# A change to a kernel

A Trainium2 kernel in Tile. Each change is traced through the code before it is run; then its result is given, and at the end why.

## The inputs

From the reference program:

~~~python
D_MODEL = 2048
BATCH = 1
SEQ = 256
DEPTH = 1
MEM_LEN = 256
CONV_DIM = D_MODEL // 2
CONV_KERNEL = 31
SCONV_DIM = D_MODEL // 2
SCONV_KERNEL = 3
XATTN_DIM = D_MODEL // 2
XATTN_HEADS = 4
XATTN_HEAD_DIM = XATTN_DIM // XATTN_HEADS
N_BRANCH = 3
D_FF = 4 * D_MODEL
EPS = 1e-6
IN_SIZES = (CONV_DIM, CONV_DIM, SCONV_DIM, SCONV_DIM, SCONV_DIM, XATTN_DIM, N_BRANCH * D_MODEL)
IN_DIM = int(sum(IN_SIZES))
IN_SPLITS = tuple(int(v) for v in np.cumsum(IN_SIZES)[:-1])
kernel_name = "hybrid_conformer_shortconv_memxattn_block"
_drawn_inputs = setup_inputs
def setup_inputs(seed: int = 0) -> dict:
    key = jax.random.key(seed)
    ks = jax.random.split(key, 24)
    f32 = jnp.float32
    def nrm(k, shape, scale):
        return jax.random.normal(k, shape, f32) * scale
    def gain(k, shape):
        return 1.0 + 0.02 * jax.random.normal(k, shape, f32)
    L, D = DEPTH, D_MODEL
    return {
        "x": nrm(ks[0], (BATCH, SEQ, D), 1.0),
        "mem": nrm(ks[1], (BATCH, MEM_LEN, D), 1.0),
        "g_mix_pre": gain(ks[2], (L, D)),
        "w_in": nrm(ks[3], (L, D, IN_DIM), D ** -0.5),
        "conv_a_w": nrm(ks[4], (L, CONV_KERNEL, CONV_DIM), CONV_KERNEL ** -0.5),
        "conv_a_b": nrm(ks[5], (L, CONV_DIM), 0.02),
        "ln_a_g": gain(ks[6], (L, CONV_DIM)),
        "ln_a_b": nrm(ks[7], (L, CONV_DIM), 0.02),
        "w_a_out": nrm(ks[8], (L, CONV_DIM, D), CONV_DIM ** -0.5),
        "conv_b_w": nrm(ks[9], (L, SCONV_KERNEL, SCONV_DIM), SCONV_KERNEL ** -0.5),
        "w_b_out": nrm(ks[10], (L, SCONV_DIM, D), SCONV_DIM ** -0.5),
        "g_mem": gain(ks[11], (L, D)),
        "w_kv": nrm(ks[12], (L, D, 2 * XATTN_DIM), D ** -0.5),
        "w_x_out": nrm(ks[13], (L, XATTN_DIM, D), XATTN_DIM ** -0.5),
        "w_o": nrm(ks[14], (L, D, D), D ** -0.5),
        "g_mix_post": gain(ks[15], (L, D)),
        "g_mlp_pre": gain(ks[16], (L, D)),
        "w_up": nrm(ks[17], (L, D, D_FF), D ** -0.5),
        "w_down": nrm(ks[18], (L, D_FF, D), D_FF ** -0.5),
        "g_mlp_post": gain(ks[19], (L, D)),
    }
def setup_inputs(seed=0):
    import zlib
    import numpy as np
    out = dict(_drawn_inputs(seed))
    spreads = {}
    factors = {'conv_a_b': 3.23,
     'ln_a_g': 28.102,
     'ln_a_b': 30.125,
     'g_mem': 8.0,
     'g_mix_post': 3.691,
     'g_mlp_pre': 13.712,
     'g_mlp_post': 18.513}
    for name, (base, spread) in spreads.items():
        noise = np.random.default_rng([zlib.crc32(name.encode()), seed]).standard_normal(out[name].shape)
        drawn = base * np.exp(spread * noise) if base else spread * noise
        out[name] = __import__('jax').numpy.asarray(drawn.astype(out[name].dtype))
    for name, factor in factors.items():
        out[name] = (out[name] * factor).astype(out[name].dtype)
    return out
~~~

## The kernel

This version passes the check below.

~~~python
from contextlib import ExitStack
import concourse.bass as bass
import concourse.tile as tile
from concourse import mybir
from concourse.masks import make_identity
from concourse._compat import with_exitstack
F32 = mybir.dt.float32
F32R = mybir.dt.float32r
BF16 = mybir.dt.bfloat16
AF = mybir.ActivationFunctionType
ALU = mybir.AluOpType
AX = mybir.AxisListType
P = 128
D = 2048
T = 256
KD = D // P
CH = 1024
NH = 4
HD = 256
FF = 8192
EPS = 1e-6
KA = 31
KB = 3
NC5 = 512
QS = HD ** -0.5
C_AV, C_AG, C_SB, C_SC, C_SX, C_Q, C_G = 0, 1024, 2048, 3072, 4096, 5120, 6144
V_MIX, V_MEM, V_MLP = 0, 16, 32
V_CAB, V_LNG, V_LNB = 48, 56, 64
V_CBW = 72
V_CAW = 96
V_N = 96 + KA * 8
TAPS = 3
X_PAIRS = ((0, 8), (1, 9), (2, 10))
GATES = ((0, 3), (2, 3), (0, 3))
O_PAIRS = ((0, 4), (1, 5), (2, 6))
D_PAIRS = ((0, 4), (1, 5))
TQ = ((0, 0), (1, 0), (0, 1), (1, 1))
LOOK = 4
PRIO = 400
RAW = 6
@with_exitstack
def tile_hybrid_block(ctx, tc, x, head, xT, mem, memT, vecs, w_in, w_a_out, w_b_out, w_kv, w_x_out, w_o,
                      g_mix_post, w_up, w_down, g_mlp_post, out):
    nc = tc.nc
    const = ctx.enter_context(tc.tile_pool(name="const", bufs=1))
    wp = ctx.enter_context(tc.tile_pool(name="wp", bufs=2))
    big = ctx.enter_context(tc.tile_pool(name="big", bufs=13))
    sm = ctx.enter_context(tc.tile_pool(name="sm", bufs=2))
    dram = ctx.enter_context(tc.tile_pool(name="dram", bufs=1, space=bass.MemoryType.DRAM))
    ps = ctx.enter_context(tc.tile_pool(name="ps", bufs=8, space=bass.MemoryType.PSUM))
    uid = [0]
    def name(p):
        uid[0] += 1
        return f"{p}_{uid[0]}"
    def bank():
        return ps.tile([P, 512], F32, tag="bank", name=name("bank"))
    def t8(shape, dt=F32):
        return big.tile(shape, dt, tag="t8", name=name("t8"))
    def t1k(cols=T, bufs=6):
        return sm.tile([P, cols], F32, tag=f"t{cols}", name=name("s"), bufs=bufs)
    def tiny(cols, bufs=12):
        return sm.tile([P, cols], F32, tag=f"tiny{cols}", name=name("y"), bufs=bufs)
    def mm(o, a, b, start, stop):
        nc.tensor.matmul(o, a, b, start=start, stop=stop)
    units = []
    ready = []
    pace = [None]
    def plan(w, row0, col0, nk=KD, sizes=None, gain=None):
        k = 0
        got = []
        for s in sizes or [2] * (nk // 2):
            units.append((w, row0 + k * P, col0, s, None if gain is None else gain + k))
            got.append((len(units) - 1, k, s))
            k += s
        return got
    def plan_rows(w, row0, col0, nk, pairs=(), lead=2, hold=0):
        taken = [k for p in pairs for k in p]
        rows = [("row", k, None) for k in range(nk) if k not in taken]
        parts = [(4 * j + at, what, k, j) for j, (k0, k1) in enumerate(pairs)
                 for what, k, at in (("first", k0, 0), ("second", k1, 1), ("outer", k0, 4.5), ("inner", k0, 6.5))]
        parts = [p[1:] for p in sorted(parts)]
        order, among = rows[:lead], rows[lead:-1]
        for n, p in enumerate(parts):
            while n >= hold and among and (len(among) - 0.5) * (len(parts) - hold) >= (len(rows) - 1 - lead) * (len(parts) - n):
                order.append(among.pop(0))
            order.append(p)
        got = []
        for what, k, j in order + among + rows[-1:]:
            units.append((w, row0 + k * P, col0, (what, j), None))
            got.append((what, k, j, len(units) - 1))
        return got, pairs
    held = {}
    def row_tiles():
        return (wp.tile([P, 2, NC5], F32R, tag="wh", name=name("wh"), bufs=5),
                wp.tile([P, 2, NC5], F32R, tag="wl", name=name("wl"), bufs=5))
    def fetch_row(w, r0, c0, what, j):
        part = slice(0, 2)
        if what == "inner":
            raw = held.pop(("first", j))
            del held["second", j]
        else:
            raw = wp.tile([P, 2, NC5], F32, tag="raw", name=name("raw"), bufs=RAW)
        if what == "outer":
            a, b = held["first", j], held["second", j]
            nc.vector.tensor_tensor(raw[:, 0], a[:, 1], b[:, 0], ALU.add)
            nc.vector.tensor_tensor(raw[:, 1], raw[:, 0], b[:, 1], ALU.add)
        elif what != "inner":
            nc.sync.dma_start(raw, w[r0:r0 + P, c0:c0 + 2 * NC5].rearrange("p (c n) -> p c n", c=2))
            held[what, j] = raw
            if what == "first":
                part = slice(1, 2)
        h, l = row_tiles()
        nc.scalar.copy(h[:, part], raw[:, part])
        pace[0] = nc.vector.tensor_tensor(l[:, part], raw[:, part], h[:, part].bitcast(F32), ALU.subtract).ins
        if what == "first":
            nc.gpsimd.dma_start(raw[:, 1], raw[:, 0], accum_op=ALU.add)
        elif what == "second":
            nc.gpsimd.dma_start(held["first", j][:, 0], raw[:, 0], accum_op=ALU.add)
        ready.append([(h[:, q], l[:, q]) for q in range(2)])
    def fetch_next():
        w, r0, c0, s, gain = units[len(ready)]
        if isinstance(s, tuple):
            return fetch_row(w, r0, c0, *s)
        raw = wp.tile([P, s, NC5], F32, tag="raw", name=name("raw"), bufs=RAW)
        nc.sync.dma_start(raw, w[r0:r0 + s * P, c0:c0 + NC5].rearrange("(k p) n -> p k n", p=P))
        h = wp.tile([P, s, NC5], F32R, tag="wh", name=name("wh"), bufs=5)
        l = wp.tile([P, s, NC5], F32R, tag="wl", name=name("wl"), bufs=5)
        if gain is None:
            nc.scalar.copy(h, raw)
            pace[0] = nc.vector.tensor_tensor(l, raw, h.bitcast(F32), ALU.subtract).ins
        else:
            for j in range(s):
                g = vec[:, gain + j:gain + j + 1]
                nc.scalar.mul(h[:, j, :], raw[:, j, :], g)
                pace[0] = nc.vector.scalar_tensor_tensor(l[:, j, :], raw[:, j, :], g, h[:, j, :].bitcast(F32),
                                                         ALU.mult, ALU.subtract).ins
        parts = [(h[:, j, :], l[:, j, :]) for j in range(s)]
        ready.append(parts)
    def fetch(upto):
        with tc.high_priority(offset=PRIO):
            while len(ready) <= min(upto, len(units) - 1):
                fetch_next()
    taps = []
    steps = []
    def between(ntaps=TAPS):
        if steps:
            steps.pop(0)()
        with tc.issue_after(pace[0]):
            for _ in range(min(ntaps, len(taps))):
                taps.pop(0)()
    def soon():
        return tc.high_priority(offset=2 * PRIO)
    def drain():
        while steps:
            steps.pop(0)()
    def in_unit(u):
        fetch(u + LOOK)
        return ready[u]
    def mm_channels(acc, k0, nk, parts, act, low_first, ts=None):
        lo = 0 if ts is None else ts.start
        both = [b.rearrange("p (h t) -> p h t", h=2) for b in acc]
        both = both if ts is None else [b[:, :, ts] for b in both]
        acts = [act(k0 + j) if ts is None else act(k0 + j)[:, :, ts] for j in range(len(parts))]
        def high():
            for j, (wh, wl) in enumerate(parts):
                for c in range(4):
                    mm(both[c], wh[:, c * P:(c + 1) * P], acts[j], k0 + j == 0 and lo == 0, k0 + j == nk - 1)
        def low():
            for j, (wh, wl) in enumerate(parts):
                for c in range(4):
                    mm(both[c][:, 0], wl[:, c * P:(c + 1) * P], acts[j][:, 0], False, False)
        for part in (low, high) if low_first else (high, low):
            part()
    def channels_first(group, act, nk=KD, late=None):
        acc = [bank() for _ in range(4)]
        turn = {u: (len(group) - n) % 2 == 1 for n, (u, k0, s) in enumerate(group)}
        turn[group[0][0]] = False
        lists = [group]
        if late is not None:
            lag = len(late) // 2
            lists = [group[lag:]]
            for t in range(2):
                for u, k0, s in group[:lag]:
                    w = in_unit(u)
                    mm_channels(acc, k0, nk, w, act, turn[u], slice(t * P, (t + 1) * P))
                    late.pop(0)()
        for u, k0, s in lists[0]:
            w = in_unit(u)
            mm_channels(acc, k0, nk, w, act, turn[u])
            if (k0 + s) % 4 == 0:
                between()
        return acc
    def mm_tokens(b, t, k, nk, wh, wl, a, cs=slice(0, NC5)):
        ts = slice(t * P, (t + 1) * P)
        b = b[:, :cs.stop - cs.start]
        mm(b, a[:, 0, ts], wh[:, cs], k == 0, False)
        mm(b, a[:, 0, ts], wl[:, cs], False, False)
        mm(b, a[:, 1, ts], wh[:, cs], False, k == nk - 1)
    def tokens_first(group, act, nk=KD, late=None, fine=False):
        acc = [bank() for _ in range(3 if fine else 2)]
        parts = [[(acc[0], slice(0, NC5))], [(acc[1], slice(0, NC5))]]
        if fine:
            parts[1] = [(acc[1], slice(0, T)), (acc[2], slice(T, NC5))]
        def do(group, t, parts):
            for u, k0, s in group:
                w = in_unit(u)
                for j in range(s):
                    for b, cs in parts:
                        mm_tokens(b, t, k0 + j, nk, *w[j], act(k0 + j), cs)
        for unit in group if late is None else group[:-4]:
            u, k0, s = unit
            w = in_unit(u)
            for j in range(s):
                for t in range(2):
                    for b, cs in parts[t]:
                        mm_tokens(b, t, k0 + j, nk, *w[j], act(k0 + j), cs)
            if (k0 + s) % 4 == 0:
                between()
        if late is not None:
            for t in range(2):
                do(group[-4:-2], t, parts[t])
                late.pop(0)(acc)
                for part in parts[t]:
                    do(group[-2:], t, [part])
                    late.pop(0)(acc)
        return acc
    def block(rows, act, forms=None, gathered=None):
        todo = []
        rows, pairs = rows
        def tile_of(k, t):
            return lambda: [act(k)[:, i, t * P:(t + 1) * P] for i in range(2)]
        def form(j, i):
            return lambda: [f[:, j, i, :] for f in forms]
        for what, k, j, u in rows:
            if what == "row":
                todo += [(u, f"C{t + 1}{2 - q}", tile_of(k, t), q) for t, q in TQ]
            elif what == "first":
                todo.append((u, "P1", tile_of(k, 0), 1))
            elif what == "second":
                todo += [(u, "C11", tile_of(k, 0), 1), (u, "C12", form(j, 3), 0)]
            elif what == "outer":
                todo += [(u, "P6", form(j, 1), 0), (u, "C21", tile_of(pairs[j][1], 1), 1)]
            else:
                todo += [(u, "Q5", form(j, 0), 1), (u, "P7", form(j, 2), 0)]
        todo[:8] = sorted(todo[:8], key=lambda x: x[1])
        last = {x[1]: i for i, x in enumerate(todo)}
        end = max((i for c, i in last.items() if c[0] != "C"), default=None)
        acc = {}
        for i, (u, c, a, q) in enumerate(todo):
            wh, wl = in_unit(u)[q]
            ah, al = a()
            first = c not in acc
            if first:
                acc[c] = bank()
            mm(acc[c], ah, wh, first, False)
            mm(acc[c], ah, wl, False, False)
            mm(acc[c], al, wh, False, i == last[c])
            if i == end:
                with soon():
                    gathered(acc)
            if i % 8 == 7:
                between()
        return acc
    def t512():
        return sm.tile([P, NC5], F32, tag="u512", name=name("u"), bufs=3)
    def gather(acc, sums):
        p1, u2 = sums(0, 1), t512()
        nc.scalar.copy(p1, acc["P1"])
        nc.vector.tensor_tensor(u2, acc["P6"], p1, ALU.add)
        nc.vector.tensor_tensor(sums(1, 1), acc["P7"], u2, ALU.add)
        nc.vector.tensor_tensor(sums(0, 0), acc["Q5"], u2, ALU.subtract)
        nc.vector.tensor_tensor(sums(1, 0), acc["Q5"], sums(1, 1), ALU.subtract)
    def gather_add(acc, sums):
        p1, u3 = t512(), t512()
        nc.scalar.copy(p1, acc["P1"])
        nc.vector.tensor_tensor(sums(0, 1), acc["P1"], sums(0, 1), ALU.add)
        nc.vector.tensor_tensor(p1, acc["P6"], p1, ALU.add)
        nc.vector.tensor_tensor(u3, acc["P7"], p1, ALU.add)
        nc.vector.tensor_tensor(p1, acc["Q5"], p1, ALU.subtract)
        nc.vector.tensor_tensor(sums(1, 1), sums(1, 1), u3, ALU.add)
        nc.vector.tensor_tensor(u3, acc["Q5"], u3, ALU.subtract)
        nc.vector.tensor_tensor(sums(0, 0), sums(0, 0), p1, ALU.add)
        nc.vector.tensor_tensor(sums(1, 0), sums(1, 0), u3, ALU.add)
    def halves(b, dst):
        t = t1k()
        nc.scalar.copy(t, b[:, T:])
        nc.vector.tensor_tensor(dst, b[:, :T], t, ALU.add)
    def split(src, dst_h, dst_l):
        nc.scalar.copy(dst_h, src)
        nc.vector.tensor_tensor(dst_l, src, dst_h.bitcast(F32), ALU.subtract)
    def pair(tiles):
        return lambda k: tiles[k // 4][:, k % 4]
    g_gate, g_y, g_up, g_dn = {}, {}, {}, {}
    g_q = [plan(w_in, 0, C_Q + i * NC5, sizes=[1, 1] + [2] * 7 if i == 0 else None) for i in range(2)]
    g_k, g_v, g_ag, g_av = [None] * 2, [None] * 2, [None] * 2, [None] * 2
    def plan_conformer(i):
        g_ag[i] = plan(w_in, 0, C_AG + i * NC5)
        g_av[i] = plan(w_in, 0, C_AV + i * NC5)
    plan_conformer(0)
    plan_conformer(1)
    for i in range(2):
        g_k[i] = plan(w_kv, 0, i * NC5)
        g_v[i] = plan(w_kv, 0, CH + i * NC5)
    def lagged(b, w):
        for n in range(2):
            g_gate[b, n] = plan_rows(w_in, 0, C_G + b * D + n * 2 * NC5, KD, X_PAIRS[:GATES[b][n]])
            g_y[b, n] = plan_rows(w, 0, n * 2 * NC5, 8)
    g_sc, g_sx, g_sb = [], [], []
    lagged(2, w_x_out)
    for i in range(2):
        g_sc.append(plan(w_in, 0, C_SC + i * NC5))
        g_sx.append(plan(w_in, 0, C_SX + i * NC5))
        g_sb.append(plan(w_in, 0, C_SB + i * NC5))
    lagged(1, w_b_out)
    lagged(0, w_a_out)
    g_o = [plan_rows(w_o, 0, 0, KD, O_PAIRS, hold=5), None] + [plan(w_o, 0, n * NC5) for n in (2, 3)]
    for blk in range(4):
        for g in range(4):
            g_up[blk, g] = plan(w_up, 0, blk * D + g * NC5, gain=V_MLP)
        for n in range(2):
            if blk < 3 or n == 0:
                g_dn[blk, n] = plan_rows(w_down, blk * D, n * 2 * NC5, KD, D_PAIRS, lead=4)
    for n in (2, 3):
        g_dn[3, n] = plan(w_down, 3 * D, n * NC5)
    vec = const.tile([P, V_N], F32, name="vec")
    ones = const.tile([P, P], F32, name="ones")
    nc.vector.memset(ones, 1.0)
    warm = const.tile([P, 1], F32, name="warm")
    nc.scalar.activation(warm, ones[:, 0:1], AF.Square)
    raws = {}
    def load_T(src, goff, tiles, k0, n):
        if src is head:
            both = t8([P, 1 + T])
            nc.sync.dma_start(both, head)
            raw = both[:, 1:].rearrange("p (k t) -> p k t", k=1)
        else:
            raw = t8([P, n, T])
            nc.sync.dma_start(raw, src[k0 * P:(k0 + n) * P, :].rearrange("(k p) t -> p k t", p=P))
        raws.setdefault(goff, []).append(raw)
        if k0 % 4 == 0:
            tiles.append(t8([P, 4, 2, T], F32R))
        for j in range(n):
            k = k0 + j
            g = both[:, 0:1] if src is head else vec[:, goff + k:goff + k + 1]
            hl = tiles[k // 4][:, k % 4]
            nc.scalar.mul(hl[:, 0, :], raw[:, j, :], g)
            nc.vector.scalar_tensor_tensor(hl[:, 1, :], raw[:, j, :], g, hl[:, 0, :].bitcast(F32),
                                           ALU.mult, ALU.subtract)
    xt, mt = [], []
    load_T(head, V_MIX, xt, 0, 1)
    fetch_next()
    nc.sync.dma_start(vec[:, :V_CAB], vecs[:, :V_CAB])
    fetch_next()
    for k0, n, nf in ((1, 3, 1), (4, 4, 2), (8, 4, 2), (12, 4, 2)):
        load_T(xT, V_MIX, xt, k0, n)
        for _ in range(nf):
            fetch_next()
    xg, mg = pair(xt), pair(mt)
    nc.sync.dma_start(vec[:, V_CAB:], vecs[:, V_CAB:])
    ident = const.tile([P, P], F32, name="ident")
    make_identity(nc, ident)
    mhalf = const.tile([P, 2], F32, name="mhalf")
    nc.gpsimd.memset(mhalf, -0.5)
    mean = [None]
    def rsqrt_mean(ssq, n, cols=2):
        v = tiny(cols)
        mean[0] = nc.vector.tensor_scalar(v, ssq, 1.0 / n, EPS, ALU.mult, ALU.add).ins
        r = tiny(cols)
        nc.gpsimd.tensor_tensor(r, v, mhalf[:, :cols], ALU.pow)
        return r
    def over_partitions(r, dst):
        b = bank()
        for t in range(2):
            dg = t1k(P, bufs=2)
            nc.vector.tensor_scalar(dg, ident, r[:, t:t + 1], None, ALU.mult)
            mm(b[:, t * P:(t + 1) * P], ones, dg, t == 0, t == 1)
        nc.vector.tensor_copy(dst, b[:, :T])
    def square_sum(goff, j, acc):
        raw = raws[goff][j]
        nc.scalar.activation(raw, raw, AF.Square)
        d = t1k() if j else acc
        nc.vector.tensor_reduce(d, raw.rearrange("p k t -> p t k"), AX.X, ALU.add)
        if j:
            nc.vector.tensor_tensor(acc, acc, d, ALU.add)
    def token_rsqrt(acc, n):
        b = bank()
        for t in range(2):
            mm(b[:, t:t + 1], acc[:, t * P:(t + 1) * P], ones[:, 0:1], t == 0, t == 1)
        return rsqrt_mean(b[:, 0:2], n)
    qt, kt, vt, oT, r_of = [None] * 2, [None] * 2, [None] * 2, [None] * 2, {}
    rx_bc = const.tile([P, T], F32, name="rx_bc")
    rm_bc = const.tile([P, T], F32, name="rm_bc")
    qsc = const.tile([P, 2], F32, name="qsc")
    nqsc = const.tile([P, 2], F32, name="nqsc")
    def queries(i, banks):
        qt[i] = t8([P, 4, 2, T], F32R)
        for c, b in enumerate(banks):
            s = t1k()
            halves(b, s)
            split(s, qt[i][:, c, 0, :], qt[i][:, c, 1, :])
    def keys(i, banks):
        kt[i] = t8([P, 4, 2, T], F32R)
        for c, b in enumerate(banks):
            s = t1k()
            halves(b, s)
            s2 = t1k()
            nc.vector.tensor_tensor(s2, s, rm_bc, ALU.mult)
            split(s2, kt[i][:, c, 0, :], kt[i][:, c, 1, :])
    def values(i, banks):
        vt[i] = v = t8([P, 2, 2, NC5], F32R)
        rm = r_of["m"]
        for m_, b in enumerate(banks):
            nc.scalar.mul(v[:, m_, 0, :], b, rm[:, m_:m_ + 1])
            nc.vector.scalar_tensor_tensor(v[:, m_, 1, :], b, rm[:, m_:m_ + 1], v[:, m_, 0, :].bitcast(F32),
                                           ALU.mult, ALU.subtract)
    def stats_x():
        r_of["x"] = rx = token_rsqrt(rx_bc, D)
        nc.vector.tensor_scalar(qsc, rx, QS, None, ALU.mult)
        nc.vector.tensor_scalar(nqsc, rx, -QS, None, ALU.mult)
    def stats_m():
        r_of["m"] = token_rsqrt(rm_bc, D)
    def attention(i, hd):
        st = {}
        def scores():
            sc = bank()
            for t in range(2):
                ts = slice(t * P, (t + 1) * P)
                o = sc[:, t * T:(t + 1) * T]
                for c in range(2):
                    q, kk = qt[i][:, 2 * hd + c], kt[i][:, 2 * hd + c]
                    mm(o, q[:, 0, ts], kk[:, 0], t == 0 and c == 0, False)
                    mm(o, q[:, 0, ts], kk[:, 1], False, False)
                    mm(o, q[:, 1, ts], kk[:, 0], False, t == 1 and c == 1)
            mx = tiny(2)
            nc.vector.tensor_reduce(mx, sc.rearrange("p (t m) -> p t m", t=2), AX.X, ALU.max)
            nb = tiny(2)
            nc.vector.tensor_tensor(nb, mx, nqsc, ALU.mult)
            st["pr"] = pr = t1k(2 * T, bufs=2)
            z = tiny(2)
            for t in range(2):
                nc.scalar.activation(pr[:, t * T:(t + 1) * T], sc[:, t * T:(t + 1) * T], AF.Exp,
                                     bias=nb[:, t:t + 1], scale=qsc[:, t:t + 1], accum_out=z[:, t:t + 1])
            rz = tiny(2)
            nc.vector.reciprocal(rz, z)
            for t in range(2):
                nc.vector.tensor_scalar(pr[:, t * T:(t + 1) * T], pr[:, t * T:(t + 1) * T], rz[:, t:t + 1], None,
                                        ALU.mult)
        def turn():
            pT = bank()
            for t in range(2):
                for m_ in range(2):
                    nc.tensor.transpose(pT[:, m_ * T + t * P:m_ * T + (t + 1) * P],
                                        st["pr"][:, t * T + m_ * P:t * T + (m_ + 1) * P], ident)
            st["pt"] = pt = sm.tile([P, 2, 2, T], F32R, tag="pt", name=name("pt"), bufs=1)
            split(pT.rearrange("p (m t) -> p m t", m=2), pt[:, :, 0, :], pt[:, :, 1, :])
        def mix():
            pt, v = st["pt"], vt[i]
            if hd == 0:
                oT[i] = t8([P, 4, 2, T], F32R)
            banks = []
            for c in range(2):
                b = bank()
                cs = slice((2 * hd + c) * P, (2 * hd + c + 1) * P)
                mm(b, v[:, 0, 0, cs], pt[:, 0], True, False)
                mm(b[:, :T], v[:, 0, 1, cs], pt[:, 0, 0], False, False)
                mm(b[:, :T], v[:, 1, 1, cs], pt[:, 1, 0], False, False)
                mm(b, v[:, 1, 0, cs], pt[:, 1], False, True)
                banks.append(b)
            for c, b in enumerate(banks):
                s = t1k()
                halves(b, s)
                split(s, oT[i][:, 2 * hd + c, 0, :], oT[i][:, 2 * hd + c, 1, :])
        return scores, turn, mix
    a_pad = big.tile([P, 8, KA - 1 + T], F32, tag="apad", name="a_pad", bufs=1)
    nc.gpsimd.memset(a_pad[:, :, 0:KA - 1], 0.0)
    conv = t8([P, 8, T])
    def tap(c, k):
        w = vec[:, V_CAW + k * 8 + c:V_CAW + k * 8 + c + 1]
        src = a_pad[:, c, k:k + T]
        if k == 0:
            nc.vector.tensor_scalar(conv[:, c, :], src, w, vec[:, V_CAB + c:V_CAB + c + 1], ALU.mult, ALU.add)
        else:
            nc.vector.scalar_tensor_tensor(conv[:, c, :], src, w, conv[:, c, :], ALU.mult, ALU.add)
    def conformer_in(i):
        sg = t8([P, 4, T])
        for c, b in enumerate(channels_first(g_ag[i], xg)):
            s = t1k()
            halves(b, s)
            nc.vector.tensor_tensor(s, s, rx_bc, ALU.mult)
            nc.scalar.activation(s, s, AF.Sigmoid)
            nc.vector.tensor_tensor(sg[:, c, :], s, rx_bc, ALU.mult)
        for c, b in enumerate(channels_first(g_av[i], xg)):
            s = t1k()
            halves(b, s)
            nc.vector.tensor_tensor(a_pad[:, i * 4 + c, KA - 1:], s, sg[:, c, :], ALU.mult)
        taps.extend(lambda c=c, k=k: tap(c, k) for k in range(KA) for c in range(4 * i, 4 * i + 4))
    def mem_part(k):
        load_T(memT, V_MEM, mt, 4 * k, 4)
    def sq_x(*parts):
        for j in parts:
            square_sum(V_MIX, j, rx_bc)
    def sq_m(j):
        square_sum(V_MEM, j, rm_bc)
    queries(0, channels_first(g_q[0], xg))
    steps += [lambda: sq_x(0, 1), lambda: sq_x(2, 3), lambda: sq_x(4), stats_x, lambda: over_partitions(r_of["x"], rx_bc),
              lambda: mem_part(0), lambda: mem_part(1), lambda: mem_part(2), lambda: mem_part(3),
              lambda: sq_m(0), lambda: sq_m(1), lambda: sq_m(2), lambda: sq_m(3), stats_m,
              lambda: over_partitions(r_of["m"], rm_bc)]
    queries(1, channels_first(g_q[1], xg))
    conformer_in(0)
    conformer_in(1)
    drain()
    keys(0, channels_first(g_k[0], mg))
    values(0, tokens_first(g_v[0], mg))
    a0, a1 = attention(0, 0), attention(0, 1)
    steps += [lambda: None, a0[0], a1[0], a0[1], a0[2], a1[1], a1[2]]
    keys(1, channels_first(g_k[1], mg))
    values(1, tokens_first(g_v[1], mg))
    drain()
    a0, a1 = attention(1, 0), attention(1, 1)
    steps += [lambda: None, a0[0], a1[0], a0[1], a0[2], a1[1], a1[2]]
    m = [None, None]
    def quarter_sums(tiles, pairs, into):
        n = len(pairs)
        f = t8([P, n, 4, P])
        both = t8([P, 2, n, T])
        for i in range(2):
            k = pairs[0][i]
            hl = tiles[k // 4][:, k % 4:k % 4 + n]
            nc.vector.tensor_tensor(both[:, i], hl[:, :, 0, :].bitcast(F32), hl[:, :, 1, :].bitcast(F32), ALU.add)
        a11, a21, a12, a22 = (both[:, i, :, t * P:(t + 1) * P] for i in range(2) for t in range(2))
        nc.vector.tensor_tensor(f[:, :, 0, :], a21, a22, ALU.subtract)
        nc.vector.tensor_tensor(f[:, :, 1, :], f[:, :, 0, :], a11, ALU.subtract)
        nc.vector.tensor_tensor(f[:, :, 2, :], a11, a21, ALU.subtract)
        nc.vector.tensor_tensor(f[:, :, 3, :], a12, f[:, :, 1, :], ALU.add)
        fh, fl = t8([P, n, 4, P], F32R), t8([P, n, 4, P], F32R)
        split(f, fh, fl)
        into.extend([fh, fl])
    xf, of = [], []
    def gates(b, n):
        s = t8([P, 2, 2, NC5])
        acc = block(g_gate[b, n], xg, xf, lambda acc: gather(acc, lambda t, q: s[:, t, q, :]))
        with soon():
            for t, q in TQ:
                src = acc[f"C{t + 1}{2 - q}"]
                if GATES[b][n]:
                    nc.vector.tensor_tensor(s[:, t, q, :], src, s[:, t, q, :], ALU.add)
                    src = s[:, t, q, :]
                nc.scalar.activation(s[:, t, q, :], src, AF.Sigmoid, scale=r_of["x"][:, t:t + 1])
        return s
    def out_of(b, n, act, s):
        acc = block(g_y[b, n], act)
        if b == 2:
            m[n] = t8([P, 2, 2, NC5])
        for t, q in TQ:
            y, mn, sn = acc[f"C{t + 1}{2 - q}"], m[n][:, q, t, :], s[:, t, q, :]
            if b == 2:
                nc.vector.tensor_tensor(mn, y, sn, ALU.mult)
            else:
                nc.vector.tensor_tensor(sn, y, sn, ALU.mult)
                nc.vector.tensor_tensor(mn, mn, sn, ALU.add)
    def branch(b, act, behind=lambda n: None, amid=lambda n: None):
        for n in range(2):
            s = gates(b, n)
            if n == 0:
                drain()
            amid(n)
            out_of(b, n, act, s)
            behind(2 * n)
            behind(2 * n + 1)
    steps.append(lambda: quarter_sums(xt, X_PAIRS, xf))
    branch(2, pair(oT))
    uT = [None, None]
    for i in range(2):
        cx = t8([P, 4, KB - 1 + T])
        nc.gpsimd.memset(cx[:, :, 0:KB - 1], 0.0)
        for c, b in enumerate(channels_first(g_sc[i], xg)):
            s = t1k()
            halves(b, s)
            nc.vector.tensor_tensor(cx[:, c, KB - 1:], s, rx_bc, ALU.mult)
        for c, b in enumerate(channels_first(g_sx[i], xg)):
            s = t1k()
            halves(b, s)
            nc.vector.tensor_tensor(s, s, rx_bc, ALU.mult)
            nc.vector.tensor_tensor(cx[:, c, KB - 1:], cx[:, c, KB - 1:], s, ALU.mult)
        u = t8([P, 4, T])
        for c in range(4):
            for k in range(KB):
                w = vec[:, V_CBW + k * 8 + i * 4 + c:V_CBW + k * 8 + i * 4 + c + 1]
                if k == 0:
                    nc.vector.tensor_scalar(u[:, c, :], cx[:, c, 0:T], w, None, ALU.mult)
                else:
                    nc.vector.scalar_tensor_tensor(u[:, c, :], cx[:, c, k:k + T], w, u[:, c, :], ALU.mult, ALU.add)
            nc.vector.tensor_tensor(u[:, c, :], u[:, c, :], rx_bc, ALU.mult)
        banks = channels_first(g_sb[i], xg)
        uT[i] = t8([P, 4, 2, T], F32R)
        for c, b in enumerate(banks):
            s = t1k()
            halves(b, s)
            nc.vector.tensor_tensor(s, s, u[:, c, :], ALU.mult)
            split(s, uT[i][:, c, 0, :], uT[i][:, c, 1, :])
    aT = [None, None]
    ln = {}
    def every_channel(v):
        return v.rearrange("p (o t) -> p o t", o=1).broadcast_to([P, 8, T])
    def channel_sum(src):
        ln["s"] = s = t1k()
        nc.vector.tensor_reduce(s, src.rearrange("p c t -> p t c"), AX.X, ALU.add)
    def ln_mean():
        b = bank()
        mm(b[:, :T], ones, ln["s"], True, True)
        mu = t1k()
        nc.vector.tensor_scalar(mu, b[:, :T], 1.0 / CH, None, ALU.mult)
        nc.vector.tensor_tensor(conv, conv, every_channel(mu), ALU.subtract)
    def ln_square():
        sq = t8([P, 8, T])
        nc.scalar.activation(sq, conv, AF.Square)
        channel_sum(sq)
    def ln_var():
        ln["r"] = token_rsqrt(ln["s"], CH)
    def ln_scale():
        bc = t1k()
        over_partitions(ln["r"], bc)
        nc.vector.tensor_tensor(conv, conv, every_channel(bc), ALU.mult)
    def swish():
        sg = t8([P, 8, T])
        for c in range(8):
            g, bb = vec[:, V_LNG + c:V_LNG + c + 1], vec[:, V_LNB + c:V_LNB + c + 1]
            nc.scalar.activation(sg[:, c, :], conv[:, c, :], AF.Sigmoid, bias=bb, scale=g)
            nc.vector.tensor_scalar(conv[:, c, :], conv[:, c, :], g, bb, ALU.mult, ALU.add)
        nc.vector.tensor_tensor(conv, conv, sg, ALU.mult)
    def ln_out(i):
        aT[i] = t8([P, 4, 2, T], F32R)
        split(conv[:, i * 4:(i + 1) * 4, :], aT[i][:, :, 0, :], aT[i][:, :, 1, :])
    branch(1, pair(uT))
    while taps:
        taps.pop(0)()
    steps += [lambda: channel_sum(conv), ln_mean, ln_square, ln_var, ln_scale, swish, lambda: ln_out(0),
              lambda: ln_out(1)]
    merged = [None] * 4
    def turn_merged(n):
        mtile = t8([P, 4, 2, T], F32R)
        for j in range(2):
            b = bank()
            bv = b.rearrange("p (k t) -> p k t", k=2)
            for k in range(2):
                for t in range(2):
                    nc.tensor.transpose(bv[:, k, t * P:(t + 1) * P],
                                        m[n // 2][:, n % 2, t, (2 * j + k) * P:(2 * j + k + 1) * P], ident)
            split(bv, mtile[:, 2 * j:2 * j + 2, 0, :], mtile[:, 2 * j:2 * j + 2, 1, :])
        merged[n] = mtile
    def sums_for_o(n):
        if n == 1:
            steps.append(lambda: quarter_sums(merged, O_PAIRS, of))
    branch(0, lambda k: pair(aT)(k), behind=lambda n: steps.append(lambda: turn_merged(n)), amid=sums_for_o)
    xr, x2 = [], []
    gp = a_pad.rearrange("p c t -> p (c t)")[:, :D]
    nc.sync.dma_start(gp, g_mix_post.partition_broadcast(P))
    for t in range(2):
        xr.append(t8([P, D]))
        nc.sync.dma_start(xr[t], x[t * P:(t + 1) * P, :])
        x2.append(t8([P, D]))
    sso = [const.tile([P, 4], F32, name=f"sso{t}") for t in range(2)]
    ss2 = [const.tile([P, 4], F32, name=f"ss2{t}") for t in range(2)]
    ssf = [const.tile([P, 4 + t], F32, name=f"ssf{t}") for t in range(2)]
    def junk():
        return sm.tile([P, NC5], BF16, tag="junk", name=name("junk"), bufs=2)
    def after_o(n, t, b):
        ns = slice(n * NC5, (n + 1) * NC5)
        nc.scalar.activation(junk(), b, AF.Square, accum_out=sso[t][:, n:n + 1])
        nc.vector.tensor_tensor(x2[t][:, ns], b, gp[:, ns], ALU.mult)
    def row_rsqrt(ss):
        q = tiny(1)
        nc.vector.tensor_reduce(q, ss, AX.X, ALU.add)
        return rsqrt_mean(q, D, cols=1)
    h2 = [t8([P, 4, 2, T], F32R) for _ in range(4)]
    def residual(t):
        ro = row_rsqrt(sso[t])
        for n in range(4):
            ns = slice(n * NC5, (n + 1) * NC5)
            nc.vector.scalar_tensor_tensor(x2[t][:, ns], x2[t][:, ns], ro, xr[t][:, ns], ALU.mult, ALU.add)
    def turn_x2(t, n):
        b = bank()
        bv = b.rearrange("p (k t) -> p k t", k=4)
        ts = slice(t * P, (t + 1) * P)
        for k in range(4):
            kk = n * 4 + k
            nc.tensor.transpose(bv[:, k, :], x2[t][:, kk * P:(kk + 1) * P], ident)
        with soon():
            split(bv, h2[n][:, :, 0, ts], h2[n][:, :, 1, ts])
    def o_part(t, q):
        return x2[t][:, q * NC5:(q + 1) * NC5]
    acc = block(g_o[0], pair(merged), of, lambda acc: gather(acc, o_part))
    for t, q in TQ:
        nc.vector.tensor_tensor(o_part(t, q), acc[f"C{t + 1}{2 - q}"], o_part(t, q), ALU.add)
        after_o(q, t, o_part(t, q))
    for t, b in enumerate(tokens_first(g_o[2], pair(merged))):
        after_o(2, t, b)
    drain()
    def o_0a(acc):
        pass
    def o_0b(acc):
        with soon():
            after_o(3, 0, acc[0])
            residual(0)
    def o_1a(acc):
        turn_x2(0, 0)
        turn_x2(0, 1)
    def o_1b(acc):
        with soon():
            after_o(3, 1, acc[1])
            residual(1)
        turn_x2(0, 2)
        turn_x2(0, 3)
    tokens_first(g_o[3], pair(merged), late=[o_0a, o_0b, o_1a, o_1b])
    turns = [lambda n=n: turn_x2(1, n) for n in range(4)]
    r2 = tiny(2)
    r2_bc = rm_bc
    def stats_2():
        for t in range(2):
            for n in range(4):
                ns = slice(n * NC5, (n + 1) * NC5)
                nc.scalar.activation(junk(), x2[t][:, ns], AF.Square, accum_out=ss2[t][:, n:n + 1])
            q = tiny(1)
            nc.vector.tensor_reduce(q, ss2[t], AX.X, ALU.add)
            v = tiny(1)
            nc.vector.tensor_scalar(v, q, 1.0 / D, EPS, ALU.mult, ALU.add)
            nc.gpsimd.tensor_tensor(r2[:, t:t + 1], v, mhalf[:, :1], ALU.pow)
    gq = a_pad.rearrange("p c t -> p (c t)")[:, :D]
    def load_gq():
        nc.sync.dma_start(gq, g_mlp_post.partition_broadcast(P))
    x2_kept = [dram.tile([P, D], F32, tag=f"x2{t}", name=f"x2_kept{t}") for t in range(2)]
    def keep_x2():
        for t in range(2):
            nc.sync.dma_start(x2_kept[t], x2[t])
    late_rf = []
    acc2 = [t8([P, D]) for _ in range(2)]
    def after_down(blk, n, t, b, c0=0, c1=NC5):
        b = b[:, :c1 - c0]
        ns = slice(n * NC5 + c0, n * NC5 + c1)
        nc.vector.tensor_tensor(acc2[t][:, ns], b, acc2[t][:, ns], ALU.add)
        if blk == 3:
            j = n + (c0 > 0)
            nc.scalar.activation(junk()[:, c0:c1], acc2[t][:, ns], AF.Square, accum_out=ssf[t][:, j:j + 1])
            nc.vector.tensor_tensor(res[t][:, ns], acc2[t][:, ns], gq[:, ns], ALU.mult)
    def finish(t, rf, c0, c1):
        ns = slice(c0, c1)
        nc.vector.scalar_tensor_tensor(res[t][:, ns], res[t][:, ns], rf, x2[t][:, ns], ALU.mult, ALU.add)
        nc.sync.dma_start(out[t * P:(t + 1) * P, ns], res[t][:, ns])
    def down_sums(fd, j, qa, qb):
        s = t512().rearrange("p (i t) -> p i t", i=4)
        nc.vector.tensor_tensor(s[:, 0, :], qa[:, P:], qb[:, P:], ALU.subtract)
        nc.vector.tensor_tensor(s[:, 1, :], s[:, 0, :], qa[:, :P], ALU.subtract)
        nc.vector.tensor_tensor(s[:, 2, :], qa[:, :P], qa[:, P:], ALU.subtract)
        nc.vector.tensor_tensor(s[:, 3, :], qb[:, :P], s[:, 1, :], ALU.add)
        split(s, fd[:, 0, j], fd[:, 1, j])
    for blk in range(4):
        f, kept = [], []
        fd = t8([P, 2, len(D_PAIRS), 4, P], F32R)
        for g in range(4):
            first = blk == 0 and g == 0
            if first:
                steps += [stats_2, lambda: over_partitions(r2, r2_bc), keep_x2, load_gq]
            banks = channels_first(g_up[blk, g], pair(h2),
                                   late=turns if first else None)
            ft = t8([P, 4, 2, T], F32R)
            for c, b in enumerate(banks):
                s = t1k()
                halves(b, s)
                nc.vector.scalar_tensor_tensor(s, s, 0.0, r2_bc, ALU.max, ALU.mult)
                paired = c < len(D_PAIRS)
                q = (sm.tile([P, T], F32, tag="kept", name=name("q"), bufs=len(D_PAIRS)) if g == 0 and paired else t1k())
                nc.vector.tensor_tensor(q, s, s, ALU.mult)
                split(q, ft[:, c, 0, :], ft[:, c, 1, :])
                if g == 0 and paired:
                    kept.append(q)
                elif g == 1 and paired:
                    down_sums(fd, c, kept[c], q)
            f.append(ft)
        if blk == 3:
            res = [t8([P, D]) for _ in range(2)]
            for t in range(2):
                x2[t] = t8([P, D])
                nc.sync.dma_start(x2[t], x2_kept[t])
        forms = [fd[:, i] for i in range(2)]
        for n in range(2 if blk < 3 else 1):
            def part(t, q):
                return acc2[t][:, (2 * n + q) * NC5:(2 * n + q + 1) * NC5]
            acc = block(g_dn[blk, n], pair(f), forms,
                        lambda acc: gather(acc, part) if blk == 0 else gather_add(acc, part))
            for t, q in TQ:
                after_down(blk, 2 * n + q, t, acc[f"C{t + 1}{2 - q}"])
        for n in (2, 3) if blk == 3 else ():
            if n == 3:
                def none(acc):
                    pass
                def d_0(acc):
                    after_down(3, 3, 0, acc[0])
                    rf = row_rsqrt(ssf[0])
                    for n in range(3):
                        finish(0, rf, n * NC5, (n + 1) * NC5)
                    late_rf.append(rf)
                def d_1a(acc):
                    after_down(3, 3, 1, acc[1], 0, T)
                def d_1(acc):
                    after_down(3, 3, 1, acc[2], T, NC5)
                    rf = row_rsqrt(ssf[1])
                    with tc.issue_after(mean[0]):
                        finish(0, late_rf[0], 3 * NC5, D)
                    for c0, c1 in ((0, 256), (256, 768), (768, 1408), (1408, D)):
                        finish(1, rf, c0, c1)
                tokens_first(g_dn[blk, n], pair(f), late=[none, d_0, none, d_1a, d_1], fine=True)
            else:
                for t, b in enumerate(tokens_first(g_dn[blk, n], pair(f))):
                    after_down(blk, n, t, b)
def _layout(inputs):
    import numpy as np
    def arr(n):
        return np.asarray(inputs[n])
    def cols(v):
        return v.reshape(-1, P).T
    x, mem = arr("x")[0], arr("mem")[0]
    caw, cbw = arr("conv_a_w")[0], arr("conv_b_w")[0]
    vecs = np.concatenate(
        [cols(arr("g_mix_pre")[0]), cols(arr("g_mem")[0]), cols(arr("g_mlp_pre")[0]), cols(arr("conv_a_b")[0]),
         cols(arr("ln_a_g")[0]), cols(arr("ln_a_b")[0]), cols(cbw), cols(caw)], axis=1)
    head = np.concatenate([arr("g_mix_pre")[0][:P, None], x.T[:P]], axis=1)
    arrays = {"x": x, "head": head, "xT": x.T, "mem": mem, "memT": mem.T, "vecs": vecs}
    for n in ("w_in", "w_a_out", "w_b_out", "w_kv", "w_x_out", "w_o", "g_mix_post", "w_up", "w_down", "g_mlp_post"):
        arrays[n] = arr(n)[0]
    return {f"in_{n}": np.ascontiguousarray(a) for n, a in arrays.items()}
def kernel(**inputs):
    import concourse.bacc as bacc
    from concourse.bass_utils import run_bass_kernel_spmd
    arrays = _layout(inputs)
    nc = bacc.Bacc("TRN2", target_bir_lowering=False, num_devices=1)
    args = [nc.dram_tensor(n, a.shape, mybir.dt.from_np(a.dtype), kind="ExternalInput").ap()
            for n, a in arrays.items()]
    args.append(nc.dram_tensor("out_0", (T, D), F32, kind="ExternalOutput").ap())
    with tile.TileContext(nc) as tc:
        tile_hybrid_block(tc, *args)
    r = run_bass_kernel_spmd(nc, [arrays], core_ids=[0])
    return r.results[0]["out_0"].reshape(1, T, D)
~~~

## The check

Each version is built for the chip and then run in the instruction-level simulator with its race detector on. The run must end, and the outputs must be finite and agree with the reference within bounds. A version can fail by a data race, a semaphore race, a deadlock, NaN or inf, wrong values, a read of memory that it has not written, or a refusal by the build. The simulator fills memory that was never written with NaN and refuses most reads of bytes that still belong to an earlier tile. Tile gives a tile its slot at its first write; tiles of one tag take their slots in the order in which the code first writes them, while other ready work may be reordered; a deadlock over slots is found when the kernel is built.

## Change 1, to the kernel above

~~~diff
--- before.py
+++ after.py
@@ -33,7 +33,7 @@
 X_PAIRS = ((0, 8), (1, 9), (2, 10))
 GATES = ((0, 3), (2, 3), (0, 3))
 O_PAIRS = ((0, 4), (1, 5), (2, 6))
-D_PAIRS = ((0, 4), (1, 5))
+D_PAIRS = ((0, 4), (1, 5), (2, 6))
 TQ = ((0, 0), (1, 0), (0, 1), (1, 1))
 LOOK = 4
 PRIO = 400
@@ -262,7 +262,7 @@
                 between()
         return acc
     def t512():
-        return sm.tile([P, NC5], F32, tag="u512", name=name("u"), bufs=3)
+        return sm.tile([P, NC5], F32, tag="u512", name=name("u"), bufs=2)
     def gather(acc, sums):
         p1, u2 = sums(0, 1), t512()
         nc.scalar.copy(p1, acc["P1"])
@@ -313,7 +313,7 @@
         g_sb.append(plan(w_in, 0, C_SB + i * NC5))
     lagged(1, w_b_out)
     lagged(0, w_a_out)
-    g_o = [plan_rows(w_o, 0, 0, KD, O_PAIRS, hold=5), None] + [plan(w_o, 0, n * NC5) for n in (2, 3)]
+    g_o = [plan_rows(w_o, 0, 0, KD, O_PAIRS, hold=8), None] + [plan(w_o, 0, n * NC5) for n in (2, 3)]
     for blk in range(4):
         for g in range(4):
             g_up[blk, g] = plan(w_up, 0, blk * D + g * NC5, gain=V_MLP)
@@ -690,6 +690,7 @@
             split(bv, h2[n][:, :, 0, ts], h2[n][:, :, 1, ts])
     def o_part(t, q):
         return x2[t][:, q * NC5:(q + 1) * NC5]
+    steps.insert(0, lambda: None)
     acc = block(g_o[0], pair(merged), of, lambda acc: gather(acc, o_part))
     for t, q in TQ:
         nc.vector.tensor_tensor(o_part(t, q), acc[f"C{t + 1}{2 - q}"], o_part(t, q), ALU.add)
@@ -753,16 +754,18 @@
         nc.vector.tensor_tensor(s[:, 1, :], s[:, 0, :], qa[:, :P], ALU.subtract)
         nc.vector.tensor_tensor(s[:, 2, :], qa[:, :P], qa[:, P:], ALU.subtract)
         nc.vector.tensor_tensor(s[:, 3, :], qb[:, :P], s[:, 1, :], ALU.add)
-        split(s, fd[:, 0, j], fd[:, 1, j])
+        split(s, fd[0][:, j], fd[1][:, j])
     for blk in range(4):
         f, kept = [], []
-        fd = t8([P, 2, len(D_PAIRS), 4, P], F32R)
+        fd = []
         for g in range(4):
             first = blk == 0 and g == 0
             if first:
                 steps += [stats_2, lambda: over_partitions(r2, r2_bc), keep_x2, load_gq]
             banks = channels_first(g_up[blk, g], pair(h2),
                                    late=turns if first else None)
+            if g == 1:
+                fd += [t8([P, len(D_PAIRS), 4, P], F32R) for _ in range(2)]
             ft = t8([P, 4, 2, T], F32R)
             for c, b in enumerate(banks):
                 s = t1k()
@@ -782,11 +785,10 @@
             for t in range(2):
                 x2[t] = t8([P, D])
                 nc.sync.dma_start(x2[t], x2_kept[t])
-        forms = [fd[:, i] for i in range(2)]
         for n in range(2 if blk < 3 else 1):
             def part(t, q):
                 return acc2[t][:, (2 * n + q) * NC5:(2 * n + q + 1) * NC5]
-            acc = block(g_dn[blk, n], pair(f), forms,
+            acc = block(g_dn[blk, n], pair(f), fd,
                         lambda acc: gather(acc, part) if blk == 0 else gather_add(acc, part))
             for t, q in TQ:
                 after_down(blk, 2 * n + q, t, acc[f"C{t + 1}{2 - q}"])
~~~

### Trace

1. Hunks.
- `D_PAIRS` gains `(2, 6)`: touches `g_dn` plans, tag `kept` (bufs 3), `paired`, `down_sums`, `fd`.
- Tag `u512`: bufs 3 to 2; users `gather`, `gather_add`, `down_sums`.
- `g_o[0]`: `hold` 5 to 8, a new order of units, tags `raw`, `wh`, `wl`, `bank`.
- `steps.insert(0, lambda: None)`: each queued step runs one `between()` later; touches `of`, `merged`.
- `split(s, fd[0][:, j], fd[1][:, j])`, with `fd` now two `t8` tiles [P,3,4,128] F32R made at g == 1.
- `forms` dropped; `fd` goes to `block`.

2. Order for `g_o[0]`. Rows are 3,7,8..15; `order` = 3,7; `among` = 8..14 (7); last row 15. Sorted keys give F0 S0 F1 O0 S1 I0 F2 O1 S2 I1 O2 I2. For n ≥ 8 the test is (len−0.5)·4 ≥ 7·(12−n). n=8: 26 ≥ 28 is false. n=9: 26, 22 ≥ 21 pop rows 8, 9. n=10: 18, 14 ≥ 14 pop 10, 11. n=11: 10 ≥ 7 pops 12. Result: r3 r7 F0 S0 F1 O0 S1 I0 F2 O1 S2 r8 r9 I1 r10 r11 O2 r12 I2 r13 r14 r15.

3. Entries of `todo`: r3, r7 0-7; F0 8; S0 9-10; F1 11; O0 12-13; S1 14-15; I0 16-17; F2 18; O1 19-20; S2 21-22; r8 23-26; r9 27-30; I1 31-32; O2 41-42; I2 47-48; 61 in all. `between()` follows i = 7, 15, 23, 31, 39, 47, 55.

4. What is in `steps` when the block starts? In `branch(0)`: `turn_merged(0)` and `(1)` are queued after n=0 and run at the first two `between()` calls of `gates(0, 1)`. `amid(1)` queues `quarter_sums(merged, O_PAIRS, of)`; `out_of(0, 1)` has 32 entries, so it runs at i=7. It reads k = 0..2 and 4..6, that is `merged[0]` and `merged[1]`, both set. Then `turn_merged(2)` and `(3)` are queued. With the insert: no-op at 7, `turn_merged(2)` at 15, `turn_merged(3)` at 23. `of` holds fh, fl long before entry 10.

5. Is a `merged` tile read before it exists? `tile_of` resolves `act(k)` at its entry. Entries 0-22 use k ≤ 7. r8 at entry 23 needs `merged[2]`, written after 15. r10, r11 use `merged[2]`. r12 at 43 needs `merged[3]`, written after 23. Each write comes before its read in program order.

6. PSUM in this block. C11, C12, C21, C22 (0-7), P1 (8), P6 (12) make six. `turn_merged(2)` after 15 takes two banks: eight, both released by `split`. Q5 and P7 at 16-17 take those. After 23 all eight are accumulators, and `turn_merged(3)` asks for two more banks. P1, P6, Q5, P7 are released only by `gathered(acc)` at `end` = 48 (last P7); the C banks only after entry 60.

7. Does that close a cycle? Entries 24-42 need no new bank and only `merged[0..2]`, and ready work may be reordered past the waiting transposes. `gather` needs entries 47-48 (I2), whose PE operands are `of` and I2's weights, not `merged[3]`. But r12 (43-46) stands before I2 and needs `merged[3]`. Its matmuls accumulate into C11..C22, which I2 does not touch, so I2 could pass r12 on PE if its weights get slots.

8. Slots for I2's weights. `wh`/`wl` have 5 slots, first written in unit order: O2, r12, I2, r13, r14, r15. r12's pair is held until its matmuls run; units before r12 can all finish (r8-r11 use `merged[2]`; O2's C21 entry uses k=6). I2 is next after r12, so it gets one of four free slots. Its raw is `held["first", 2]`, already allocated and filled by `nc.gpsimd.dma_start(held["first", j][:, 0], ...)`. I2 runs, `gather` runs, four banks free, `turn_merged(3)` writes, r12 proceeds. `gather` needs one `u512` and `x2` slices.

9. How did the passing order stand? With hold=5 the test is (len−0.5)·7 ≥ 7·(12−n): n=6 pops row 8 (6.5 ≥ 6). Entries: I0 16-17, r8 18-21. Steps ran at 7 and 15: at 7 four banks plus two; at 15 six plus two, before Q5. So the passing code placed both turns while banks were free. The new code is the first to request banks with eight accumulators open, and relief depends on PE issuing entries 24-48 ahead of transposes traced earlier, with I2 ahead of r12. The `mtile` for `merged[3]` (tag `t8`) is first written only after those transposes; `gather`'s targets `x2[t]` are also `t8`, with first write `nc.scalar.copy(p1, acc["P1"])` at entry 48 in code order, after the `split` into `mtile`.

10. That is decisive. `x2.append(t8([P, D]))` has no write before `gather`: `sums(0, 1)` is `x2[0][:, 512:1024]`, first written inside `gather`. Tiles of one tag are first written in code order, so `x2[0]` cannot be written before `mtile` of `turn_merged(3)`, written after entry 23. `mtile` waits for its `split`, which waits for transposes, which wait for a bank. A bank frees only when P1's readers finish; its only reader is the copy into `x2[0]`. P6 needs `p1`; P7 and Q5 need `u2`. The C banks need r12, which needs `mtile`. The escape of step 8 is shut: bank → `gather` → `x2[0]` → `mtile` → bank.

11. Down plans. Rows 3,7,8..15, lead=4: the first rows 3,7,8,9, all in `f`, complete beforehand. `paired` is c < 3; `kept` holds 3 of 3; pair (2,6) is `ft` c=2 of g=0 and g=1, matching `down_sums(fd, 2, kept[2], q)`. `fd[i][:, j]` is [P,4,128] like `s`; 6 KiB each fits the 8 KiB slot; `form(j, i)` indexes `f[:, j, i, :]` correctly. All j are written at g == 1.

12. `u512` with 2 slots: `gather_add` holds `p1` and `u3` together, exactly two; `gather` and `down_sums` hold one, released by readers that need no further `u512`. SBUF: −2 KiB there, +1 KiB for `kept`. `t8` at blk 3 after up: `acc2` 2, `f` 4, `fd` 2, `res` 2, `x2` 2 = 12 of 13; during up `h2` 4, `acc2` 2, `fd` 2, `f` 4 = 12; blk 0 has no `acc2` yet and `x2` leaves after `keep_x2`.

13. Weighing. The down-projection changes close on their counts. The inserted step moves `turn_merged(3)` to a point where eight accumulators fill PSUM, and the tag order of `t8` puts `gather`'s first write behind it. That cycle holds on every schedule, so the forecast is a slot deadlock, found at build.

Verdict before the run: it deadlocks (chance of passing: 14 in 100).

### Result

The version deadlocked.

~~~text
DeadlockException: Deadlock detected!
Tile bank_1335_7140 (needed by I-7141, InstMatmult from kernel.py::648) is waiting for a slot of tag 'bank' of pool 'ps' (bufs=8); all of that tag's slots are held by bank_1292_6977, bank_1296_6991, bank_1297_6998, bank_1298_7005, bank_1302_7019, bank_1311_7050, bank_1321_7091, bank_1322_7095.
Tile wh_1359_7278 (needed by I-7280, InstTensorCopy from kernel.py::129) is waiting for a slot of tag 'wh' of pool 'wp' (bufs=5); all of that tag's slots are held by wh_1341_7184, wh_1346_7212, wh_1349_7230, wh_1352_7242, wh_1355_7260.
Tile raw_1382_7402 (needed by I-7403, InstDMACopy from kernel.py::125) is waiting for a slot of tag 'raw' of pool 'wp' (bufs=6); all of that tag's slots are held by raw_1358_7276, raw_1361_7294, raw_1364_7312, raw_1373_7348, raw_1376_7366, raw_1379_7384.
If the tiles on a line above must be live at the same time, raise bufs= for their tag or give some of them another tag.
  line 842, in kernel: with tile.TileContext(nc) as tc:
~~~

## Trying a fix

Step 10 found this fault. Counting names makes `bank_1335` the first bank of `turn_merged(3)`, and its eight holders the four C sums, `P1`, `P6`, `Q5`, `P7` (1302, 1311, 1321, 1322). `steps.insert(0, lambda: None)` set it off; a repair must request that turn while two banks remain free.

~~~diff
--- before.py
+++ after.py
@@ -691,5 +691,4 @@
     def o_part(t, q):
         return x2[t][:, q * NC5:(q + 1) * NC5]
-    steps.insert(0, lambda: None)
     acc = block(g_o[0], pair(merged), of, lambda acc: gather(acc, o_part))
     for t, q in TQ:
~~~

The turns now follow entries 7 and 15, with four and six accumulators open, so each gets its banks before `Q5` and `P7`, and `mtile` precedes `x2[0]` without needing `gather`. `hold=8`, three `D_PAIRS`, two `u512` slots and the two `fd` tiles stay. Twelve of thirteen `t8` slots suffice in the last block. What remains is a hidden fault in the down projection: slot order, or rounding from the third pair. Both look unlikely. Chance of passing: 86 in 100.

The patched version passed the check.

The run confirms that moving the turns back to entries 7 and 15 cures the deadlock for the check; the patched version was not run on a chip. The kept hunks passed together, none tested alone. The patch gives up the one-`between()` delay. "a repair must request that turn while two banks remain free" is too strong: one would do, as the second bank can reuse its slot after `split`, and another tag for `x2` would also break this cycle.

## Why change 1 failed

The deciding rule is the check's: tiles of one tag are first written in code order, even where other work may pass. A step that needs a slot of a full tag is therefore safe only if what frees a slot does not wait, directly or through another tag's order, for that step's own output. Before the change, four and six open accumulators protected the turns. The Trainium skill ("PSUM — Partial Sum Buffer") gives eight banks per partition.

On a chip. The build stops while the instructions are being ordered, so no program exists and nothing reaches a chip.

On a chip. The build stops while the instructions are being ordered, so no program exists and nothing reaches a chip.

The trace in hindsight. Step 10 decided it, resting on the bank count of step 6 and the `t8` write order of step 9. The unit order, the 61 entries and `end` = 48 recount correctly.

Step 8 is false where it says "`gather` runs, four banks free", and so also in what it draws from that, that `turn_merged(3)` writes and r12 proceeds. No accumulator was freed: the message lists all eight as holders. Step 10 withdrew it. The other half of step 8, that I2 passes r12, is borne out, since r12's wh_1341 is still held and I2's tile is not.

The patched version keeps `hold=8`, three `D_PAIRS`, two `u512` slots and the two `fd` tiles made at g == 1. Its pass bears out steps 11 and 12 for the simulator, with these lines taken together. The run brought up no second fault.

To carry over. When a change shifts a queued step that calls `bank()` inside an accumulation loop, count the accumulators open at its new position. If the tag is full, check whether the work that would free a slot reads that step's output, or first writes a tile whose tag order puts it behind that output.
